# A change to a kernel

A Trainium2 kernel in Tile. Each change is traced through the code before it is run; then its result is given, and at the end why.

## The inputs

From the reference program:

~~~python
D_MODEL = 1024
BATCH = 1
SEQ = 1024
DEPTH = 1
DEC_BATCH = 8
DEC_SEQ = 4
PAST_LEN = 8192
PAGE_SIZE = 128
D_PLE = 256
MIX_A = 512
MIX_B = 512
N_HEADS_A = 4
HEAD_DIM_A = MIX_A // N_HEADS_A
CONV_W = 4
CHUNK_A = 64
S5_GROUP = 16
N_GROUPS_B = MIX_B // S5_GROUP
S5_STATE = 64
EPS = 1e-6
IN_COLS = 3 * MIX_A + 2 * N_HEADS_A + 2 * MIX_B
SPLIT_IDX = (MIX_A, 2 * MIX_A, 3 * MIX_A, 3 * MIX_A + N_HEADS_A,
             3 * MIX_A + 2 * N_HEADS_A, 3 * MIX_A + 2 * N_HEADS_A + MIX_B)
kernel_name = 'hymba_mlstm_s5_decode_step'
_first_inputs = setup_inputs
_narrow_inputs = setup_inputs
~~~

The reference program's inputs, by name, type and shape:

~~~text
x_prompt: float32 [1, 1024, 1024]
x_sample: float32 [8, 4, 1024]
p_prompt: float32 [1, 1, 1024, 256]
p_sample: float32 [1, 8, 4, 256]
state_mlstm_C: float32 [1, 8, 4, 128, 128]
state_mlstm_n: float32 [1, 8, 4, 128]
state_mlstm_m: float32 [1, 8, 4]
state_conv: float32 [1, 8, 3, 512]
state_s5_re: float32 [1, 8, 32, 64]
state_s5_im: float32 [1, 8, 32, 64]
ln_mix: float32 [1, 1024]
w_in: float32 [1, 1024, 2568]
b_igate: float32 [1, 4]
b_fgate: float32 [1, 4]
conv_w: float32 [1, 4, 512]
conv_b: float32 [1, 512]
w_q: float32 [1, 4, 128, 128]
w_k: float32 [1, 4, 128, 128]
w_v: float32 [1, 4, 128, 128]
ln_head: float32 [1, 512]
skip_a: float32 [1, 512]
s5_lam_re: float32 [1, 32, 64]
s5_lam_im: float32 [1, 32, 64]
s5_log_dt: float32 [1, 32, 64]
s5_B_re: float32 [1, 32, 64, 16]
s5_B_im: float32 [1, 32, 64, 16]
s5_C_re: float32 [1, 32, 16, 64]
s5_C_im: float32 [1, 32, 16, 64]
s5_D: float32 [1, 512]
w_glu: float32 [1, 512, 512]
b_glu: float32 [1, 512]
w_out: float32 [1, 1024, 1024]
w_ple: float32 [1, 256, 1024]
ln_ple: float32 [1, 1024]
w_ple_gate: float32 [1, 1024, 1024]
ln_final: float32 [1024]
~~~

## The kernel

This version passes the check below. Parts that the changes do not touch are left out, as marked.

~~~python
from contextlib import ExitStack
import concourse.bass as bass
import concourse.tile as tile
from concourse import mybir
from concourse.masks import make_identity
from concourse._compat import with_exitstack
F32 = mybir.dt.float32
F32R = mybir.dt.float32r
AF = mybir.ActivationFunctionType
ALU = mybir.AluOpType
MUL, ADD, SUB, MAX, MIN = ALU.mult, ALU.add, ALU.subtract, ALU.max, ALU.min
EPS = 1e-6
# ... lines 13 to 20 left out
CH = ((0, 384), (384, 384), (768, 288))
SLOT = 1056
@with_exitstack
def tile_hymba(ctx: ExitStack, tc: tile.TileContext, d: dict, o: list):
    nc = tc.nc
    (y_p, y_s, o_pC, o_pn, o_pm, o_pconv, o_pre, o_pim, o_sC, o_sn, o_sm, o_sconv, o_sre, o_sim) = o
    V, A, G, T = nc.vector, nc.scalar, nc.gpsimd, nc.tensor
    def dma(out, in_):
        nc.sync.dma_start(out, in_)
    def bcast(vec, n, parts=128):
        return bass.AP(tensor=vec.tensor, offset=vec.offset, ap=[[0, parts], [1, n]])
    const = ctx.enter_context(tc.tile_pool(name="const", bufs=1))
    dram = ctx.enter_context(tc.tile_pool(name="dram", bufs=1, space=bass.MemoryType.DRAM))
    ident = const.tile([128, 128], F32, name="ident")
    make_identity(nc, ident)
    mhalf = const.tile([128, 16], F32, name="mhalf")
    G.memset(mhalf, -0.5)
    ebase = const.tile([128, 32], F32, name="ebase")
    G.memset(ebase, E1)
    cols = const.tile([128, 112], F32, name="cols")
    def rsqrt(out, in_, scale, eps, tmp):
        n = in_.shape[-1]
        p = in_.shape[0]
        V.tensor_scalar(tmp, in_, scale, eps, op0=MUL, op1=ADD)
        G.tensor_tensor(out, tmp, mhalf[:p, :n], op=ALU.pow)
    ph1 = ExitStack()
    d_z = dram.tile([8, 128, 1056], F32, name="d_z")
    d_m = dram.tile([8, 128, 1056], F32, name="d_m")
    psum1 = ExitStack()
    psM = psum1.enter_context(tc.tile_pool(name="psM", bufs=3, space=bass.MemoryType.PSUM, reuse_waits="tile"))
    psT = psum1.enter_context(tc.tile_pool(name="psT", bufs=2, space=bass.MemoryType.PSUM, reuse_waits="tile"))
    psS = psum1.enter_context(tc.tile_pool(name="psS", bufs=3, space=bass.MemoryType.PSUM, reuse_waits="tile"))
    def pm(shape, name):
        return psM.tile(shape, F32, tag="mm", name=name)
    def pt(shape, name):
        return psT.tile(shape, F32, tag="tr", name=name)
# ... lines 57 to 64 stand in the diff
    def wtile(src, kk, n, name):
        raw = pw.tile([128, kk, n], F32, tag="wraw", name=f"raw_{name}", bufs=2)
        if isinstance(src, list):
            off = 0
            for s in src:
                w = s.shape[-1]
                dma(raw[:, :, off:off + w], s)
                off += w
        else:
            dma(raw, src)
        hi = pw.tile([128, kk, n], F32R, tag="whi", name=f"hi_{name}", bufs=3)
        lo = pw.tile([128, kk, n], F32R, tag="wlo", name=f"lo_{name}", bufs=3)
        with tc.high_priority():
            A.copy(hi, raw)
            G.tensor_tensor(lo, raw, hi.bitcast(F32), op=SUB)
        return hi, lo
    def mm3(ps, wh, wl, xh, xl, first, last):
        T.matmul(ps, wh, xh, start=first, stop=False)
        T.matmul(ps, wh, xl, start=False, stop=False)
        T.matmul(ps, wl, xh, start=False, stop=last)
    w_in = d["w_in"][0]
    def wcols(c0, n, k0=0, k1=8):
        return w_in[k0 * 128:k1 * 128, c0:c0 + n].rearrange("(k p) m -> p k m", p=128)
    xphase = ExitStack()
    xp = xphase.enter_context(tc.tile_pool(name="xp", bufs=1, side="right", reuse_waits="tile"))
    ln_row = xp.tile([128, 1024], F32, name="ln_row")
    dma(ln_row, bcast(d["ln_mix"], 1024))
    def x_src(i):
        if i < 8:
            return d["x_prompt"][0, i * 128:(i + 1) * 128, :]
        return d["x_sample"].rearrange("b t e -> (b t) e")
    def x_tile(i):
        n = 128 if i < 8 else 32
        xt = xp.tile([128, 1024], F32, tag="xt", name="xt", bufs=3)
        dma(xt[:n], x_src(i))
        xn = xp.tile([128, 1024], F32, tag="xn", name="xn", bufs=2)
# ... lines 101 to 107 left out
        for q in range(2):
# ... lines 109 to 112 left out
            A.copy(hi, tp[:, :, :n])
            V.tensor_tensor(aTl[c][:, 4 * q:4 * q + 4, off:off + n], tp[:, :, :n], hi.bitcast(F32), op=SUB)
    def mtile(hi, lo, evac, name):
        for c, (t0, n) in enumerate(CH):
# ... lines 117 to 119 left out
            with tc.high_priority():
# ... lines 121 to 142 left out
    skp = hcols[:, 4:8]
# ... lines 144 to 150 left out
    mlc1 = mlc
    gates = mlc.tile([128, 8, 9], F32, name="gates")
    G.memset(gates, 0.0)
# ... lines 154 to 157 left out
    def o_half(hh):
# ... lines 159 to 165 left out
        so[hh] = mlc1.tile([128, 8, 256], F32, tag="so", name=f"so{hh}", bufs=1)
        for i in range(9):
# ... lines 168 to 175 left out
            with tc.high_priority():
# ... lines 177 to 185 left out
    s5c = s5x.enter_context(tc.tile_pool(name="s5c", bufs=1, side="right", reuse_waits="tile"))
    s5t = ExitStack()
    s5p = s5t.enter_context(tc.tile_pool(name="s5p", bufs=1, side="right", reuse_waits="tile"))
    def st(n, name):
        return s5c.tile([128, n], F32, name=name)
# ... lines 191 to 193 left out
    G.tensor_tensor(dt, ebase[:, :16], cols[:, 32:48], op=ALU.pow)
    V.tensor_tensor(th, lr, dt, op=MUL)
    G.tensor_tensor(mag, ebase[:, :16], th, op=ALU.pow)
    V.tensor_tensor(th, li, dt, op=MUL)
    kq, rg, t1, t2 = st(16, "kq"), st(16, "rg"), st(16, "t1"), st(16, "t2")
    V.tensor_scalar(kq, th, INV2PI, MAGIC, op0=MUL, op1=ADD)
# ... lines 200 to 206 left out
    A.activation(t1, rg, AF.Sin, scale=0.5)
    V.tensor_tensor(t1, t1, t1, op=MUL)
    V.tensor_scalar(er, t1, -2.0, 1.0, op0=MUL, op1=ADD)
    def normal(r, i):
        V.tensor_tensor(t1, r, r, op=MUL)
        V.tensor_tensor(t2, i, i, op=MUL)
        V.tensor_tensor(t1, t1, t2, op=ADD)
        V.tensor_scalar(t1, t1, -0.5, 1.5, op0=MUL, op1=ADD)
        V.tensor_tensor(r, r, t1, op=MUL)
        V.tensor_tensor(i, i, t1, op=MUL)
    def square(dr, di, r, i):
        V.tensor_tensor(t1, r, r, op=MUL)
        V.tensor_tensor(t2, i, i, op=MUL)
        V.tensor_tensor(dr, t1, t2, op=SUB)
        V.scalar_tensor_tensor(di, r, 2.0, i, op0=MUL, op1=MUL)
# ... lines 222 to 230 left out
    V.tensor_tensor(rho, mag, mag, op=MUL)
    V.tensor_tensor(rho, rho, rho, op=MUL)
    V.tensor_tensor(rho, rho, rho, op=MUL)
# ... lines 234 to 240 left out
    pwr = s5c.tile([128, 16, 9], F32, name="pwr")
    pwi = s5c.tile([128, 16, 9], F32, name="pwi")
# ... lines 243 to 248 left out
    def bc(ap, n):
        return ap.unsqueeze(2).to_broadcast([128, ap.shape[1], n])
# ... lines 251 to 257 left out
    rAr, rAi = s5c.tile([128, 16, 8], F32, name="rAr"), s5c.tile([128, 16, 8], F32, name="rAi")
    rBr, rBi = s5c.tile([128, 16, 16], F32, name="rBr"), s5c.tile([128, 16, 16], F32, name="rBi")
# ... lines 260 to 272 left out
    V.tensor_tensor(den, lr, lr, op=MUL)
    V.tensor_tensor(t1, li, li, op=MUL)
    V.tensor_tensor(den, den, t1, op=ADD)
    V.reciprocal(den, den)
    V.tensor_tensor(t1, xr, lr, op=MUL)
    V.tensor_tensor(t2, ai, li, op=MUL)
    V.tensor_tensor(t1, t1, t2, op=ADD)
    V.tensor_tensor(gr, t1, den, op=MUL)
    V.tensor_tensor(t1, ai, lr, op=MUL)
    V.tensor_tensor(t2, xr, li, op=MUL)
    V.tensor_tensor(t1, t1, t2, op=SUB)
    V.tensor_tensor(gi, t1, den, op=MUL)
    Br = s5p.tile([128, 16, 16], F32, name="Br")
    Bi = s5p.tile([128, 16, 16], F32, name="Bi")
    for t_, s_ in ((Br, "s5_B_re"), (Bi, "s5_B_im")):
        dma(t_, d[s_][0].rearrange("(q g) p c -> (g p) q c", g=2))
    Bbr = s5c.tile([128, 16, 16], F32, name="Bbr")
    Bbi = s5c.tile([128, 16, 16], F32, name="Bbi")
# ... lines 291 to 293 left out
    Bs = s5c.tile([128, 33, 16], F32, name="Bs")
    V.memset(Bs[:, 32, :], 0.0)
    def stack(dst, re, im):
        for g2 in range(2):
            ph = slice(64 * g2, 64 * g2 + 64)
            A.copy(dst(slice(0, 64), g2), re[ph])
            A.copy(dst(slice(64, 128), g2), im[ph])
    stack(lambda ph, g2: Bs[ph, g2:32:2, :], Bbr, Bbi)
    Cr = s5c.tile([128, 16, 16], F32, name="Cr")
    Ci = s5c.tile([128, 16, 16], F32, name="Ci")
    for t_, s_ in ((Cr, "s5_C_re"), (Ci, "s5_C_im")):
        for half in range(2):
# ... lines 306 to 310 left out
            A.copy(t_[:, 8 * half:8 * half + 8, :], tp.rearrange("p (q c) -> p q c", c=16))
    x0r = s5c.tile([128, 8, 16], F32, name="x0r")
    x0i = s5c.tile([128, 8, 16], F32, name="x0i")
    for t_, s_ in ((x0r, "state_s5_re"), (x0i, "state_s5_im")):
        sn_ = s5p.tile([128, 128], F32, tag="cn", name="sn_", bufs=2)
        dma(sn_, d[s_][0].rearrange("b (q g) p -> (b q) (g p)", g=2))
        tp = pt([128, 128], "tpX")
        T.transpose(tp, sn_, ident)
        A.copy(t_.rearrange("p b q -> p (b q)"), tp)
    x0s = s5c.tile([128, 8, 32], F32, name="x0s")
    stack(lambda ph, g2: x0s[ph, :, g2:32:2], x0r, x0i)
    dsel = s5c.tile([128, 16], F32, name="dsel")
# ... lines 323 to 325 left out
    Dt = s5c.tile([128, 8], F32, name="Dt")
# ... lines 327 to 329 left out
    zt = s5p.tile([128, 512], F32, name="zt")
    V.memset(zt, 0.0)
    dK = dram.tile([16, 32, 256], F32, name="dK")
    dma(dK[:, :, 0:128], zt)
    s5t.close()
    s5 = s5x.enter_context(tc.tile_pool(name="s5", bufs=1, side="right", reuse_waits="tile"))
    d_us = [dram.tile([8, 16, 8, 144], F32, name=f"d_us{j}") for j in range(4)]
    d_y = [dram.tile([8, 16, 8, 136], F32, name=f"d_y{j}") for j in range(4)]
    fin = s5c.tile([128, 32], F32, name="fin")
    sfr = s5c.tile([128, 8, 16], F32, name="sfr")
    sfi = s5c.tile([128, 8, 16], F32, name="sfi")
    def s5_x(j):
        hi, lo = wtile(wcols(1544 + 128 * j, 128), 8, 128, f"xs{j}")
        xs = s5c.tile([128, 8, 144], F32, tag="xs", name="xs", bufs=2)
        V.memset(xs[:, 4:8, 0:8], 0.0)
        V.memset(xs[:, 0:4, 136:144], 0.0)
        def evac(c, t0, n, ps):
            n8 = min(n, 1024 - t0)
            A.copy(xs[:, :, 8 + t0 // 8:8 + (t0 + n8) // 8], ps[:, :n8].rearrange("p (k s) -> p s k", s=8))
# ... lines 349 to 355 left out
    def s5_mats(j):
        qs = slice(4 * j, 4 * j + 4)
        wtr = s5.tile([128, 4, 8, 16], F32, tag="wtr", name="wtr")
        wti = s5.tile([128, 4, 8, 16], F32, tag="wti", name="wti")
        u1 = s5.tile([128, 4, 9, 16], F32, tag="u1", name="u1")
        u2 = s5.tile([128, 4, 9, 16], F32, tag="u2", name="u2")
        def p4(ap, n):
            return ap.unsqueeze(3).to_broadcast([128, 4, n, 16])
        def b4(ap, n):
            return ap.unsqueeze(2).to_broadcast([128, 4, n, 16])
        a_r, a_i = p4(pwr[:, qs, 0:8], 8), p4(pwi[:, qs, 0:8], 8)
        cmul(V, wtr, wti, a_r, a_i, b4(Bbr[:, qs], 8), b4(Bbi[:, qs], 8), u1[:, :, :8], u2[:, :, :8])
        WV = []
        for t_, nm in ((wtr, "wvr"), (wti, "wvi")):
            tp = pt([128, 4, 128], "tpW")
            for q in range(4):
                T.transpose(tp[:, q, :], t_[:, q].rearrange("p s c -> p (s c)"), ident)
            w = s5.tile([128, 4, 128], F32, tag=nm, name=nm, bufs=2)
            A.copy(w, tp)
            WV.append(w)
        cs = s5.tile([128, 8, 9, 16], F32, tag="cs", name="cs", bufs=2)
        a_r, a_i = p4(pwr[:, qs], 9), p4(pwi[:, qs], 9)
        c_r, c_i = b4(Cr[:, qs], 9), b4(Ci[:, qs], 9)
        G.tensor_tensor(u1, a_r, c_r, op=MUL)
        G.tensor_tensor(u2, a_i, c_i, op=MUL)
        for g2 in range(2):
            ph = slice(64 * g2, 64 * g2 + 64)
            V.tensor_tensor(cs[0:64, g2:8:2], u1[ph], u2[ph], op=SUB)
        G.tensor_tensor(u1, a_r, c_i, op=MUL)
        G.tensor_tensor(u2, a_i, c_r, op=MUL)
        for g2 in range(2):
            ph = slice(64 * g2, 64 * g2 + 64)
            V.scalar_tensor_tensor(cs[64:128, g2:8:2], u1[ph], -1.0, u2[ph], op0=MUL, op1=SUB)
        kp = pv([128, 2, 128], "kp")
        for gg in range(2):
            for i in range(4):
                g = 4 * gg + i
                T.matmul(kp[32 * i:32 * i + 32, gg, :], Bs[:, 8 * j + g:8 * j + g + 2, :].rearrange("p q c -> p (q c)"),
                         cs[:, g, 0:8, :].rearrange("p t c -> p (t c)"), start=True, stop=True)
        ks = s5.tile([128, 2, 128], F32, tag="ks", name="ks")
        V.tensor_copy(ks, kp)
        for gg in range(2):
            V.scalar_tensor_tensor(ks[:, gg, 0:16], dsel, Dt[:, 2 * j + gg:2 * j + gg + 1], ks[:, gg, 0:16],
                                   op0=MUL, op1=ADD)
        for i in range(4):
            dma(dK[:, 8 * j + i:8 * j + 8:4, 128:256], ks[32 * i:32 * i + 16])
# ... lines 402 to 409 stand in the diff
            return ap.unsqueeze(2).to_broadcast([128, 4, 16, 8])
        def cb(ap):
            return ap.unsqueeze(3).to_broadcast([128, 4, 16, 8])
        cmul(G, rtr, rti, cb(rBr[:, qs]), cb(rBi[:, qs]), fb(rAr[:, qs]), fb(rAi[:, qs]), u3, u4)
        return WV, cs, tz, rtr, rti
    def s5_run(j, mats):
        WV, cs, tz, rtr, rti = mats
        us = s5.tile([128, 8, 144], F32, tag="us", name="us", bufs=1)
        dma(us, d_us[j].rearrange("s c g n -> (s c) g n"))
        y2 = s5.tile([128, 8, 136], F32, tag="y2", name="y2", bufs=1)
        for hh in range(2):
            q0 = 4 * j + 2 * hh
            vr, vi = pv([128, 2, 144], "vr"), pv([128, 2, 144], "vi")
            for v_, w in ((vr, WV[0]), (vi, WV[1])):
                for q in range(2):
                    for g2 in range(2):
                        ph = slice(64 * g2, 64 * g2 + 64)
                        T.matmul(v_[ph, q, :], w[:, 2 * hh + q, ph], us[:, 2 * (2 * hh + q) + g2, :],
                                 start=True, stop=True)
            Rr = rtr[:, 2 * hh:2 * hh + 2].rearrange("p q a b -> p q (a b)")
            Ri = rti[:, 2 * hh:2 * hh + 2].rearrange("p q a b -> p q (a b)")
            w = [s5.tile([128, 2, 128], F32, tag=f"w{i}", name=f"w{i}", bufs=1) for i in range(4)]
            V.tensor_tensor(w[0], vr[:, :, 8:136], Rr, op=MUL)
            V.tensor_tensor(w[1], vi[:, :, 8:136], Ri, op=MUL)
            V.tensor_tensor(w[2], vi[:, :, 8:136], Rr, op=MUL)
            V.tensor_tensor(w[3], vr[:, :, 8:136], Ri, op=MUL)
            A.copy(sfr[:, :, q0:q0 + 2], vr[:, :, 136:144].rearrange("p q b -> p b q"))
            A.copy(sfi[:, :, q0:q0 + 2], vi[:, :, 136:144].rearrange("p q b -> p b q"))
            V.tensor_tensor(w[0], w[0], w[1], op=ADD)
            V.tensor_tensor(w[2], w[2], w[3], op=SUB)
            zr = s5.tile([128, 2, 128], F32, tag="zr", name="zr")
            zi = s5.tile([128, 2, 128], F32, tag="zi", name="zi")
            for z_, w_ in ((zr, w[0]), (zi, w[2])):
                for q in range(2):
                    V.tensor_tensor_scan(z_[:, q, :], rho[:, q0 + q:q0 + q + 1].to_broadcast([128, 128]), w_[:, q, :],
                                         0.0, op0=MUL, op1=ADD)
            xs_ = s5.tile([128, 4, 137], F32, tag="xs_", name="xs_", bufs=2)
            G.memset(xs_[:, :, 8], 0.0)
            G.tensor_copy(xs_[:, :, 0:8], x0s[:, :, 2 * q0:2 * q0 + 4].rearrange("p b g -> p g b"))
            v = [s5.tile([128, 2, 128], F32, tag=f"w{i}", name=f"v{i}", bufs=1) for i in range(4)]
            V.tensor_tensor(v[0], zr, Rr, op=MUL)
            V.tensor_tensor(v[1], zi, Ri, op=MUL)
            G.tensor_tensor(v[2], zr, Ri, op=MUL)
            G.tensor_tensor(v[3], zi, Rr, op=MUL)
            for g2 in range(2):
                ph = slice(64 * g2, 64 * g2 + 64)
                V.tensor_tensor(xs_[0:64, g2:4:2, 9:137], v[0][ph], v[1][ph], op=SUB)
                V.tensor_tensor(xs_[64:128, g2:4:2, 9:137], v[2][ph], v[3][ph], op=ADD)
            A.copy(fin[:, 2 * q0:2 * q0 + 4], xs_[:, :, 136])
            for q in range(2):
                qi = 2 * hh + q
                ps = pv([128, 2, 136], "py")
                for g2 in range(2):
                    g = 2 * qi + g2
                    T.matmul(ps[:, g2, :], tz[:, g, :], us[:, g, 0:136], start=True, stop=False)
                    T.matmul(ps[:, g2, :], cs[:, g, 1:9, :].rearrange("p t c -> p (t c)"), xs_[:, 2 * q + g2, 0:136],
                             start=False, stop=True)
                sq = s5.tile([128, 2, 136], F32, tag="sq", name="sq", bufs=2)
                A.activation(sq, ps, AF.Square)
                V.scalar_tensor_tensor(sq, sq, 1.0 / GC, ps, op0=ADD, op1=MUL)
                A.activation(sq, sq, AF.Tanh, scale=GK * GC)
                V.scalar_tensor_tensor(y2[:, 2 * qi:2 * qi + 2, :], sq, 1.0, ps, op0=ADD, op1=MUL)
        for t in range(8):
            dma(d_y[j][:, :, t, :].rearrange("g c n -> c g n"), y2[16 * t:16 * t + 16])
    def s5_final():
        a4r = pwr[:, :, 4].unsqueeze(1).to_broadcast([128, 8, 16])
        a4i = pwi[:, :, 4].unsqueeze(1).to_broadcast([128, 8, 16])
        f1 = s5c.tile([128, 8, 16], F32, name="f1")
        f2 = s5c.tile([128, 8, 16], F32, name="f2")
        for t_, p_, q_, op in ((sfr, x0r, x0i, SUB), (sfi, x0i, x0r, ADD)):
            V.tensor_tensor(f1, a4r, p_, op=MUL)
            V.tensor_tensor(f2, a4i, q_, op=MUL)
            V.tensor_tensor(f1, f1, f2, op=op)
            V.tensor_tensor(t_, t_, f1, op=ADD)
# ... lines 484 to 490 stand in the diff
        T.transpose(tp, fin, ident)
        ob = s5c.tile([32, 128], F32, name="ob2")
        A.copy(ob, tp)
        dma(o_pre[0, 0], ob[:, 0:64])
        dma(o_pim[0, 0], ob[:, 64:128])
    for j in range(4):
        s5_x(j)
    for j in range(4):
        mats = s5_mats(j)
        s5_run(j, mats)
    s5_final()
    s5x.close()
    def z_tile(c0, idx, name):
        hi, lo = wtile(wcols(c0, 128), 8, 128, name)
        def evac(c, t0, n, ps):
            tz_ = pw.tile([128, 384], F32, tag="ztmp", name="ztmp", bufs=2)
            A.activation(tz_[:, :n], ps[:, :n], AF.Tanh, scale=0.5)
            V.scalar_tensor_tensor(tz_[:, :n], tz_[:, :n], 1.0, ps[:, :n], op0=ADD, op1=MUL)
            dma(d_z[idx, :, t0:t0 + n], tz_[:, :n])
        mtile(hi, lo, evac, name)
    o_half(0)
    colv = mlc.tile([128, 4, 32], F32, name="colv")
    scol = mlc.tile([32, 4, 4], F32, name="scol")
    senm = mlc.tile([128, 1], F32, name="senm")
    d_row = dram.tile([2, 4, 8, 128], F32, name="d_row")
    d_srow = dram.tile([3, 4, 32], F32, name="d_srow")
    cmask = mlc.tile([128, 128], F32, name="cmask")
    gx = ExitStack()
    gp_ = gx.enter_context(tc.tile_pool(name="gatep", bufs=1, reuse_waits="tile"))
    def gt_(shape, name):
        return gp_.tile(shape, F32, name=name)
    G.memset(cmask, 0.0)
    G.affine_select(out=cmask, in_=cmask, pattern=[[1, 128]], compare_op=ALU.is_ge, fill=NEG, base=0,
                    channel_multiplier=-1)
    fx = gates[:, 4:8, :]
    na, uu, zz, ww, pp = (gt_([128, 4, 9], n) for n in ("na", "uu", "zz", "ww", "pp"))
    V.scalar_tensor_tensor(na, fx, -1.0, fx, op0=MUL, op1=MIN)
    A.activation(uu, na, AF.Exp)
    V.tensor_scalar(zz, uu, 2.0, None, op0=ADD)
    V.reciprocal(zz, zz)
    V.tensor_tensor(zz, zz, uu, op=MUL)
    V.tensor_tensor(ww, zz, zz, op=MUL)
# ... lines 533 to 535 left out
    V.scalar_tensor_tensor(pp, pp, 1.0, zz, op0=ADD, op1=MUL)
    lf = gt_([128, 4, 9], "lf")
    V.tensor_scalar(lf, fx, 0.0, None, op0=MIN)
# ... lines 539 to 543 left out
    tp = pt([32, 2, 128], "tpr")
# ... lines 545 to 561 left out
    dma(o_pm[0, 0].unsqueeze(1), mc[:, 8:9])
    mp = gt_([32, 1], "mp")
    dma(mp, mc[:, 0:8])
    V.tensor_scalar(M_, M_, mp, None, op0=MAX)
    V.tensor_tensor(m_, M_, bb_, op=ADD)
    nM = gt_([32, 2, 128], "nM")
    V.tensor_scalar(nM[:, 0, :], M_, -1.0, None, op0=MUL)
    A.activation(nM[:, 1, :], M_, AF.Exp, scale=-1.0, bias=mp)
    dma(d_row.rearrange("x h c t -> (h c) x t"), nM)
# ... lines 571 to 573 left out
    A.activation(wl_, g_, AF.Exp, bias=nML)
    A.activation(en_, m_, AF.Exp, scale=-1.0)
    tp = pt([128, 3, 32], "tpk")
    for i, t_ in enumerate((g_, wl_, en_)):
        T.transpose(tp[:, i, :], t_, ident[:32, :32])
    V.tensor_copy(colv[:, 0:3], tp)
# ... lines 580 to 583 left out
    tp = pt([4, 2, 32], "tps")
    for i in range(2):
        T.transpose(tp[:, i, :], gs[:, i, :], ident[:32, :32])
    V.tensor_copy(sr, tp)
    rs1, rs2 = gt_([4, 8, 4], "rs1"), gt_([4, 8, 4], "rs2")
    V.memset(rs1, 1.0)
    V.memset(rs1[:, :, 0:1], 0.0)
    V.memset(rs2, 0.0)
    V.memset(rs2[:, :, 0:1], NEG)
    m0 = gt_([4, 8], "m0")
    dma(m0, d["state_mlstm_m"][0].rearrange("b h -> h b"))
    sb, sg, sM, sm_ = (gt_([4, 8, 4], n) for n in ("sb", "sg", "sM", "sm_"))
    def fl(ap):
        return ap.rearrange("p b t -> p (b t)")
    V.tensor_tensor_scan(fl(sb), fl(rs1), sr[:, 1, :], 0.0, op0=MUL, op1=ADD)
    V.tensor_tensor(fl(sg), sr[:, 0, :], fl(sb), op=SUB)
    V.tensor_tensor_scan(fl(sM), fl(rs2), fl(sg), NEG, op0=ADD, op1=MAX)
    m0b = m0.unsqueeze(2).to_broadcast([4, 8, 4])
    V.tensor_tensor(sM, sM, m0b, op=MAX)
    V.tensor_tensor(sm_, sM, sb, op=ADD)
    smo = gt_([4, 8], "smo")
    V.tensor_copy(smo, sm_[:, :, 3])
    dma(o_sm[0].rearrange("b h -> h b"), smo)
    srw = gt_([4, 3, 32], "srw")
    sx1, sx2, swl = gt_([4, 8, 4], "sx1"), gt_([4, 8, 4], "sx2"), gt_([4, 8, 4], "swl")
    V.tensor_scalar(srw[:, 0, :], fl(sM), -1.0, None, op0=MUL)
    V.tensor_tensor(sx1, m0b, sM, op=SUB)
    A.activation(srw[:, 1, :], fl(sx1), AF.Exp)
    A.activation(srw[:, 2, :], fl(sm_), AF.Exp, scale=-1.0)
    dma(d_srow.rearrange("x h t -> h x t"), srw)
    V.tensor_tensor(sx2, sg, sM[:, :, 3:4].to_broadcast([4, 8, 4]), op=SUB)
    A.activation(swl, sx2, AF.Exp)
    tp = pt([32, 2, 4], "tpq")
    T.transpose(tp[:, 0, :], fl(sg), ident[:4, :4])
    T.transpose(tp[:, 1, :], fl(swl), ident[:4, :4])
    V.tensor_copy(scol[:, 0:2, :], tp)
    dma(senm, d_srow[2].rearrange("h t -> (h t)").unsqueeze(1))
# ... lines 621 to 628 stand in the diff
        for k2 in range(2):
            wg.append(wtile([d["w_glu"][0][256 * k2:256 * k2 + 256, :].rearrange("(k p) m -> p k m", p=128)], 2, 512, f"wg{k2}"))
        for c, (t0, n) in enumerate(CG):
            k0 = 8 + t0 // 8
            last = n > 256
            yb = ml.tile([128, 4, 8, 32], F32, tag="yb", name="yb", bufs=1)
            if last:
                ysb = ml.tile([128, 4, 4, 8], F32, tag="ysb", name="ysb", bufs=1)
            for j in range(4):
                src = d_y[j].rearrange("g c t n -> (g c) t n")
                dma(yb[:, j, :, 0:32], src[:, :, k0:k0 + 32])
                if last:
                    dma(ysb[:, j], src[:, 0:4, 0:8])
            def views(j):
                out = [(0, 256, yb[:, j, :, 0:32].rearrange("p t n -> p n t"), 8)]
# ... lines 644 to 651 stand in the diff
                    A.activation(h_, v, AF.Copy, scale=0.5)
                    V.scalar_tensor_tensor(yl[:, j, off:off + m].rearrange("p (n t) -> p n t", t=t), v, 0.5,
                                           h_.bitcast(F32), op0=MUL, op1=SUB)
            for j in range(4):
                ps = pm([128, 288], "ps_g")
                for k in range(4):
                    hi, lo = wg[k // 2]
                    mm3(ps[:, :n], hi[:, k % 2, 128 * j:128 * j + 128], lo[:, k % 2, 128 * j:128 * j + 128],
                        yh[:, k, :n], yl[:, k, :n], k == 0, k == 3)
                zg = ml.tile([128, 288], F32, tag="zg", name="zg", bufs=2)
                dma(zg[:, :n], d_z[4 + j, :, t0:t0 + n])
                tg = ml.tile([128, 288], F32, tag="tg", name="tg", bufs=2)
                A.activation(tg[:, :n], ps[:, :n], AF.Tanh, scale=0.5, bias=bgl[:, j:j + 1])
                for off, m, v, t in views(j):
                    tv = tg[:, off:off + m].rearrange("p (n t) -> p n t", t=t)
                    V.scalar_tensor_tensor(tv, tv, 1.0, v, op0=ADD, op1=MUL)
                V.scalar_tensor_tensor(tg[:, :n], tg[:, :n], 0.125, zg[:, :n], op0=MUL, op1=MUL)
                dma(d_m[4 + j, :, t0:t0 + n], tg[:, :n])
    ml2 = ExitStack()
    mlc = ml2.enter_context(tc.tile_pool(name="mlc2", bufs=1, side="right", reuse_waits="tile"))
    wq = mlc.tile([128, 4, 128], F32, name="wq")
    wk = mlc.tile([128, 4, 128], F32, name="wk")
    wv = mlc.tile([128, 4, 128], F32, name="wv")
    for t_, nm in ((wq, "w_q"), (wk, "w_k"), (wv, "w_v")):
        dma(t_, d[nm][0].rearrange("h p e -> p h e"))
    SC = 128.0 ** -0.5
    Gm = mlc.tile([128, 4, 128], F32, name="Gm")
    scT = mlc.tile([128, 4, 24], F32, name="scT")
    gy = ExitStack()
    gq_ = gy.enter_context(tc.tile_pool(name="gq", bufs=1, side="right", reuse_waits="tile"))
    scr = gq_.tile([24, 512], F32, name="scr")
    dma(scr, d["state_conv"][0].rearrange("b j e -> (b j) e"))
    tp = pt([128, 4, 24], "tpv")
    for h in range(4):
        T.transpose(tp[:, h, :], scr[:, 128 * h:128 * h + 128], ident[:24, :24])
    V.tensor_copy(scT, tp)
    for h in range(4):
        tp = pt([128, 2, 128], "tpw")
        T.transpose(tp[:, 0, :], wq[:, h, :], ident)
        T.transpose(tp[:, 1, :], wk[:, h, :], ident)
        wT = gq_.tile([128, 2, 128], F32, tag="wT", name="wT", bufs=2)
        A.copy(wT, tp)
        gps = pv([128, 128], "gps")
        T.matmul(gps, wT[:, 0, :], wT[:, 1, :], start=True, stop=True)
        A.mul(Gm[:, h, :], gps, SC)
    gy.close()
    mx = ExitStack()
    ml = mx.enter_context(tc.tile_pool(name="ml", bufs=1, side="right", reuse_waits="tile"))
    xsm = mlc.tile([128, 4, 8, 7], F32, name="xsm")
    xcs = mlc.tile([128, 4, 32], F32, name="xcs")
    pcn = mlc.tile([128, 4, 27], F32, name="pcn")
# ... lines 703 to 709 stand in the diff
            A.copy(xm[:, 3 + t0:3 + t0 + n8], ps[:, :n8])
            if c == 2:
                V.tensor_copy(xsm[:, h, :, 3:7], ps[:, 256:288].rearrange("p (b t) -> p b t", t=4))
        V.tensor_copy(xsm[:, h, :, 0:3], scT[:, h, :].rearrange("p (b j) -> p b j", j=3))
        mtile(hi, lo, evac, "xm")
# ... lines 715 to 721 stand in the diff
        A.activation(tt_, xc, AF.Tanh)
        V.scalar_tensor_tensor(xc, tt_, 1.0, xc, op0=ADD, op1=MUL)
        a_ = ml.tile([128, 2, 8, 4], F32, tag="csm", name="csm", bufs=2)
        A.activation(a_[:, 0], xsm[:, h, :, 0:4], AF.Identity, bias=cvb[:, h:h + 1], scale=cvw[:, h:h + 1])
        for j in range(1, 4):
            V.scalar_tensor_tensor(a_[:, 0], xsm[:, h, :, j:j + 4], cvw[:, 4 * j + h:4 * j + h + 1], a_[:, 0],
                                   op0=MUL, op1=ADD)
        A.activation(a_[:, 1], a_[:, 0], AF.Tanh)
        V.scalar_tensor_tensor(xcs[:, h, :].rearrange("p (b t) -> p b t", t=4), a_[:, 1], 1.0, a_[:, 0],
# ... lines 731 to 788 stand in the diff
                        V.scalar_tensor_tensor(Cn, Cst, dcb[:, cc, 127:128], ups, op0=MUL, op1=ADD)
                    Cst = Cn
                s2 = slice(2 * c2, 2 * c2 + 2)
                V.tensor_copy(qn[:, s2], nps[:, :, 128])
# ... lines 793 to 809 stand in the diff
        A.mul(fo, fps, SC)
        dma(o_pC[0, 0, h], fo[:, 0:128])
        V.tensor_copy(pnc[:, h:h + 1], fo[:, 128:129])
    def lnorm(hs, qn, enm, p, n):
        w_ = [ml.tile([128, n], F32, tag=f"ln{i}", name=f"ln{i}", bufs=2) for i in range(5)]
        V.scalar_tensor_tensor(w_[0], qn, -1.0, qn, op0=MUL, op1=MAX)
        V.tensor_tensor(w_[0], w_[0], enm, op=MAX)
        V.reciprocal(w_[0], w_[0])
        st_ = ml.tile([128, n, 6], F32, tag="bst", name="bst", bufs=2)
        mv = ml.tile([128, n, 2], F32, tag="bmv", name="bmv", bufs=2)
        for c in range(n):
            V.bn_stats(st_[:, c, :], hs[:, c, :])
        for c in range(n):
            V.bn_aggr(mv[:, c, :], st_[:, c, :])
        V.scalar_tensor_tensor(w_[1], w_[0], 0.25, w_[0], op0=MUL, op1=MUL)
        V.tensor_tensor(w_[1], w_[1], mv[:, :, 1], op=MUL)
        rsqrt(w_[2], w_[1], 1.0, EPS, w_[3])
        V.scalar_tensor_tensor(w_[2], w_[0], 0.5, w_[2], op0=MUL, op1=MUL)
        V.scalar_tensor_tensor(w_[4], mv[:, :, 0], -1.0, w_[2], op0=MUL, op1=MUL)
        for c in range(n):
            A.activation(hs[:, c, :], hs[:, c, :], AF.Identity, bias=w_[4][:, c:c + 1], scale=w_[2][:, c:c + 1])
    bmask = mlc.tile([32, 8], F32, name="bmask")
    G.memset(bmask, 1.0)
    smask = mlc.tile([32, 4, 32], F32, name="smask")
    G.memset(smask, 0.0)
    for base_, pat, cm in ((0, [[-4, 8]], 1), (3, [[4, 8]], -1)):
        G.affine_select(out=bmask, in_=bmask, pattern=pat, compare_op=ALU.is_ge, fill=0.0, base=base_,
                        channel_multiplier=cm)
    for base_, pat, cm in ((0, [[0, 4], [-4, 8], [0, 4]], 1), (3, [[0, 4], [4, 8], [0, 4]], -1),
                           (0, [[0, 4], [4, 8], [1, 4]], -1)):
        v = smask.rearrange("p h (b t) -> p h b t", t=4)
        G.affine_select(out=v, in_=v, pattern=pat, compare_op=ALU.is_ge, fill=NEG, base=base_,
                        channel_multiplier=cm)
    smb = mlc.tile([32, 4, 32], F32, name="smb")
    dma(smb, d_srow[0].unsqueeze(0).to_broadcast([32, 4, 32]))
    sdc = mlc.tile([128, 4, 32], F32, name="sdc")
    dma(sdc, d_srow[1].unsqueeze(0).to_broadcast([128, 4, 32]))
    V.tensor_tensor(smb, smb, smask, op=ADD)
    V.tensor_tensor(smb, smb, scol[:, 0, :].unsqueeze(2).to_broadcast([32, 4, 32]), op=ADD)
    A.activation(smb, smb, AF.Exp)
    shs = mlc.tile([128, 1, 129], F32, name="shs")
    snc = mlc.tile([128, 8, 4], F32, name="snc")
    def sample_head(h):
# ... lines 853 to 855 left out
        qT = ml.tile([128, 32], F32, tag="sqT", name="sqT")
        kT = ml.tile([128, 32], F32, tag="skT", name="skT")
        A.copy(qT, qk[:, 0, :])
        A.mul(kT, qk[:, 1, :], SC)
        kv = pv([32, 2, 128], "skv")
        xv = ml.tile([128, 32], F32, tag="sxv", name="sxv")
# ... lines 862 to 864 left out
        kw = ml.tile([32, 128], F32, tag="skw", name="skw")
        V.tensor_scalar(kw, kv[:, 0, :], scol[:, 1, h:h + 1], SC, op0=MUL, op1=MUL)
        v1 = ml.tile([32, 129], F32, tag="sv1", name="sv1")
        V.memset(v1[:, 128:129], 1.0)
        A.copy(v1[:, 0:128], kv[:, 1, :])
        sps = pv([32, 32], "ssps")
        T.matmul(sps, kT, qT, start=True, stop=True)
        sd = ml.tile([32, 32], F32, tag="ssd", name="ssd")
        V.tensor_tensor(sd, smb[:, h, :], sps, op=MUL)
        qm = ml.tile([128, 8, 36], F32, tag="sqm", name="sqm")
# ... lines 875 to 877 left out
        c0 = ml.tile([128, 8, 129], F32, tag="sc0", name="sc0", bufs=1)
        dma(c0[:, :, 0:128], d["state_mlstm_C"][0, :, h].rearrange("b k v -> k b v"))
        V.tensor_copy(c0[:, :, 128], n0c.rearrange("p (b h) -> p h b", h=4)[:, h, :])
        nps = pv([32, 129], "snps")
        T.matmul(nps, sd, v1, start=True, stop=False)
        qf = qm.rearrange("p b x -> p (b x)")
        for b in range(8):
            T.matmul(nps, qf[:, 32 * b:32 * b + 32], c0[:, b, :], start=False, stop=b == 7)
        A.copy(shs[32 * h:32 * h + 32, 0, :], nps)
        dl = sdc[:, h, :].rearrange("p (b t) -> p b t", t=4)[:, :, 3:4]
        G.tensor_tensor(c0, c0, dl.to_broadcast([128, 8, 129]), op=MUL)
        for b0, nb in ((0, 3), (3, 3), (6, 2)):
            ups = pv([128, 3, 129], "sups")
            vm = ml.tile([32, 3, 129], F32, tag="svm", name="svm", bufs=2)
            G.tensor_tensor(vm[:, :nb], v1.unsqueeze(1).to_broadcast([32, nb, 129]),
                            bmask[:, b0:b0 + nb].unsqueeze(2).to_broadcast([32, nb, 129]), op=MUL)
            T.matmul(ups[:, :nb, :], kw, vm[:, :nb], start=True, stop=True)
            V.tensor_tensor(c0[:, b0:b0 + nb, :], c0[:, b0:b0 + nb, :], ups[:, :nb, :], op=ADD)
        dma(o_sC[0, :, h].rearrange("b k v -> k b v"), c0[:, :, 0:128])
        V.tensor_copy(snc[:, :, h], c0[:, :, 128])
    def sample_end():
        for t_, n, dst in ((snc.rearrange("p b h -> p (b h)"), 32, o_sn[0].rearrange("b h k -> (b h) k")),
                           (pnc, 4, o_pn[0, 0])):
            tp = pt([n, 128], "tpn")
            T.transpose(tp, t_, ident)
            ob = ml.tile([32, 128], F32, tag="sob", name="sob", bufs=1)
            A.copy(ob[:n], tp)
            dma(dst, ob[:n])
        tp = pt([27, 4, 128], "tpcv")
        for h in range(4):
            T.transpose(tp[:, h, :], pcn[:, h, :], ident)
        ob = ml.tile([27, 512], F32, tag="qd", name="cob", bufs=2)
        A.copy(ob, tp.rearrange("p h e -> p (h e)"))
        dma(o_sconv[0].rearrange("b j e -> (b j) e"), ob[0:24])
        dma(o_pconv[0, 0], ob[24:27])
        hs = shs[:, :, 0:128]
        V.scalar_tensor_tensor(hs[:, 0, :], sos, 1.0, hs[:, 0, :], op0=ADD, op1=MUL)
        lnorm(hs, shs[:, 0, 128:129], senm, 128, 1)
        tp = pt([128, 4, 32], "tpsh")
        T.transpose(tp.rearrange("p h t -> p (h t)"), hs[:, 0, :], ident)
        zt = ml.tile([128, 4, 32], F32, tag="szt", name="szt")
        dma(zt, d_z[0:4, :, 1024:1056].rearrange("h p t -> p h t"))
        sk = ml.tile([128, 4, 32], F32, tag="ssk", name="ssk")
        for h in range(4):
            G.tensor_scalar(sk[:, h, :], xcs[:, h, :], skp[:, h:h + 1], None, op0=MUL)
            V.scalar_tensor_tensor(sk[:, h, :], tp[:, h, :], lnh[:, h:h + 1], sk[:, h, :], op0=MUL, op1=ADD)
        G.tensor_tensor(sk, sk, zt, op=MUL)
        dma(d_m[0:4, :, 1024:1056].rearrange("h p t -> p h t"), sk)
    for h in range(4):
# ... lines 927 to 932 stand in the diff
    glu()
    mx.close()
    ml2.close()
    ph1.close()
    pA.close()
    psum1.close()
    ph2 = ctx.enter_context(ExitStack())
    pW = ph2.enter_context(tc.tile_pool(name="pW", bufs=1, reuse_waits="tile"))
    pH = ph2.enter_context(tc.tile_pool(name="pH", bufs=1, reuse_waits="tile"))
    ps2 = ph2.enter_context(tc.tile_pool(name="ps2", bufs=1, space=bass.MemoryType.PSUM, reuse_waits="tile"))
    d_h = dram.tile([1056, 1024], F32, name="d_h")
    def wload(src, k, nm):
        raw = pW.tile([128, 1024], F32, tag="Wraw", name="Wraw", bufs=2)
        dma(raw, src[128 * k:128 * k + 128, :])
        hi = pW.tile([128, 1024], F32R, tag="Whi", name=f"{nm}h{k}", bufs=8)
        lo = pW.tile([128, 1024], F32R, tag="Wlo", name=f"{nm}l{k}", bufs=8)
        A.copy(hi, raw)
        (V if k % 2 else G).tensor_tensor(lo, raw, hi.bitcast(F32), op=SUB)
        return hi, lo
    def rows_of(i):
        return 128 if i < 8 else 32
    hTh = [pH.tile([128, 8, rows_of(i)], F32R, name=f"hTh{i}") for i in range(9)]
    hTl = [pH.tile([128, 8, rows_of(i)], F32R, name=f"hTl{i}") for i in range(9)]
    a2 = ExitStack()
    pX = a2.enter_context(tc.tile_pool(name="pX", bufs=1, side="right", reuse_waits="tile"))
    Wo = [wload(d["w_out"][0], k, "wo") for k in range(8)]
    def out_tile(i):
        n = rows_of(i)
        t0 = 128 * i
        xt = pX.tile([128, 1024], F32, tag="xt2", name="xt2", bufs=2)
        dma(xt[:n], x_src(i))
        mh = pX.tile([128, 8, 128], F32R, tag="mh", name="mh", bufs=2)
        mlo = pX.tile([128, 8, 128], F32R, tag="mlo", name="mlo", bufs=2)
        mt = pX.tile([128, 8, 128], F32, tag="mt", name="mt", bufs=2)
        dma(mt[:, :, :n], d_m[:, :, t0:t0 + n].rearrange("k p t -> p k t"))
        A.copy(mh[:, :, :n], mt[:, :, :n])
        G.tensor_tensor(mlo[:, :, :n], mt[:, :, :n], mh[:, :, :n].bitcast(F32), op=SUB)
        for q in range(2):
            cs = slice(512 * q, 512 * q + 512)
# ... lines 972 to 979 left out
        for q in range(2):
# ... lines 981 to 984 left out
            A.copy(hi, tp[:, :, :n])
# ... lines 986 to 989 left out
    pG = ph2.enter_context(tc.tile_pool(name="pG", bufs=1, side="right", reuse_waits="tile"))
    Wg = [wload(d["w_ple_gate"][0], k, "wg") for k in range(8)]
    Wp = []
    for k in range(2):
# ... lines 994 to 997 left out
        A.copy(hi, raw)
        V.tensor_tensor(lo, raw, hi.bitcast(F32), op=SUB)
# ... lines 1000 to 1002 left out
    V.tensor_scalar(lnp, lnp, 0.5, None, op0=MUL)
    lnf = pG.tile([128, 1024], F32, name="lnf")
    dma(lnf, bcast(d["ln_final"], 1024))
    def gate_tile(i):
# ... lines 1007 to 1012 left out
        tp = ps2.tile([128, 2, 128], F32, tag="tr2", name="tr2", bufs=2)
# ... lines 1014 to 1017 left out
        A.copy(ph[:, :, :n], tp[:, :, :n])
# ... lines 1019 to 1023 left out
        for q in range(2):
            cs = slice(512 * q, 512 * q + 512)
# ... lines 1026 to 1035 left out
        for q in range(2):
            cs = slice(512 * q, 512 * q + 512)
            V.scalar_tensor_tensor(e_t[:n, cs], eps_[q][:n], sc[:n, 3:4], lnp[:n, cs], op0=MUL, op1=MUL)
        for q in range(2):
            cs = slice(512 * q, 512 * q + 512)
# ... lines 1041 to 1053 left out
        for q in range(2):
            cs = slice(512 * q, 512 * q + 512)
# ... lines 1056 to 1084 left out
~~~

## The check

Each version is built for the chip and then run in the instruction-level simulator with its race detector on. The run must end, and the outputs must be finite and agree with the reference within bounds. A version can fail by a data race, a semaphore race, a deadlock, NaN or inf, wrong values, a read of memory that it has not written, or a refusal by the build. The simulator fills memory that was never written with NaN and refuses most reads of bytes that still belong to an earlier tile. Tile gives a tile its slot at its first write; tiles of one tag take their slots in the order in which the code first writes them, while other ready work may be reordered; a deadlock over slots is found when the kernel is built. The race detector takes semaphore waits and drains, with what follows from them, as order. Queue order serves between TensorE's matmuls and transposes, except in the row-tile case below; on another engine it does not order a compute instruction's write after an earlier compute instruction's read, whatever the distance. It also counts as data races, when nothing orders them, two engines on one PSUM bank and 32-partition quadrant, reads included; two matmuls from different row tiles of one tiling mode into one bank and quadrant; and two Pool instructions in which different Q7 cores both read or both write the same 16 partitions, the cores being counted from each operand's start partition. A wait on an engine's compute instruction covers its earlier compute instructions. Most reads of SBUF or PSUM bytes last written under another tensor's name are refused, padding included.

## Change 1, to the kernel above

~~~diff
--- before.py
+++ after.py
@@ -57,8 +57,8 @@
     def pv(shape, name):
         return psS.tile(shape, F32, tag="sm", name=name)
     pA = ExitStack()
+    pa = pA.enter_context(tc.tile_pool(name="pa", bufs=1, reuse_waits="tile"))
     pw = pA.enter_context(tc.tile_pool(name="pw", bufs=1, reuse_waits="tile"))
-    pa = pA.enter_context(tc.tile_pool(name="pa", bufs=1, reuse_waits="tile"))
     mlc = pA.enter_context(tc.tile_pool(name="mlc", bufs=1, reuse_waits="tile"))
     aTh = [pa.tile([128, 8, n], F32R, name=f"aTh{c}") for c, (_, n) in enumerate(CH)]
     aTl = [pa.tile([128, 8, n], F32R, name=f"aTl{c}") for c, (_, n) in enumerate(CH)]
@@ -402,8 +402,8 @@
         tz = s5.tile([128, 8, 128], F32, tag="tz", name="tz", bufs=2)
         for s in range(8):
             dma(tz[16 * s:16 * s + 16], dK[:, 8 * j:8 * j + 8, 16 + 16 * s:144 + 16 * s])
-        rtr = s5.tile([128, 4, 16, 8], F32, tag="rtr", name="rtr", bufs=2)
-        rti = s5.tile([128, 4, 16, 8], F32, tag="rti", name="rti", bufs=2)
+        rtr = s5.tile([128, 4, 16, 8], F32, tag="rtr", name="rtr", bufs=1)
+        rti = s5.tile([128, 4, 16, 8], F32, tag="rti", name="rti", bufs=1)
         u3 = s5.tile([128, 4, 16, 8], F32, tag="u1", name="u3")
         u4 = s5.tile([128, 4, 16, 8], F32, tag="u2", name="u4")
         def fb(ap):
@@ -484,7 +484,7 @@
         for t_, dst in ((sfr, o_sre), (sfi, o_sim)):
             tp = pt([128, 128], "tpf")
             T.transpose(tp, t_.rearrange("p b q -> p (b q)"), ident)
-            ob = s5c.tile([128, 128], F32, tag="ob", name="ob", bufs=2)
+            ob = s5c.tile([128, 128], F32, tag="ob", name="ob", bufs=1)
             A.copy(ob, tp)
             dma(dst[0].rearrange("b (q g) p -> (b q) (g p)", g=2), ob)
         tp = pt([32, 128], "tpg")
@@ -621,8 +621,6 @@
     gx.close()
     for j in range(4):
         z_tile(2056 + 128 * j, 4 + j, f"zs{j}")
-    for j in range(4):
-        z_tile(512 + 128 * j, j, f"zm{j}")
     CG = ((0, 256), (256, 256), (512, 256), (768, 288))
     def glu():
         wg = []
@@ -644,8 +642,8 @@
                 if last:
                     out.append((256, 32, ysb[:, j].rearrange("p t b -> p b t"), 4))
                 return out
-            yh = ml.tile([128, 4, 288], F32R, tag="xm", name="yh", bufs=2)
-            yl = ml.tile([128, 4, 288], F32R, tag="xc", name="yl", bufs=2)
+            yh = ml.tile([128, 4, 288], F32R, tag="xc", name="yh", bufs=2)
+            yl = ml.tile([128, 4, 288], F32R, tag="ctmp", name="yl", bufs=1)
             for j in range(4):
                 for off, m, v, t in views(j):
                     h_ = yh[:, j, off:off + m].rearrange("p (n t) -> p n t", t=t)
@@ -703,7 +701,7 @@
     pnc = mlc.tile([128, 4], F32, name="pnc")
     def mtile_xm(h):
         hi, lo = wtile(wcols(128 * h, 128), 8, 128, f"xm{h}")
-        xm = ml.tile([128, 1027], F32, tag="xm", name="xm", bufs=2)
+        xm = mlc1.tile([128, 1027], F32, tag="xm", name="xm", bufs=2)
         V.memset(xm[:, 0:3], 0.0)
         def evac(c, t0, n, ps):
             n8 = min(n, 1024 - t0)
@@ -715,7 +713,7 @@
         V.tensor_copy(pcn[:, h, 0:24].rearrange("p (b j) -> p b j", j=3), xsm[:, h, :, 4:7])
         V.tensor_copy(pcn[:, h, 24:27], xm[:, 1024:1027])
         xc = ml.tile([128, 1024], F32, tag="xc", name="xc", bufs=2)
-        tt_ = ml.tile([128, 1024], F32, tag="xw", name="ctmp", bufs=1)
+        tt_ = ml.tile([128, 1024], F32, tag="ctmp", name="ctmp", bufs=1)
         A.activation(xc, xm[:, 0:1024], AF.Identity, bias=cvb[:, h:h + 1], scale=cvw[:, h:h + 1])
         for j in range(1, 4):
             V.scalar_tensor_tensor(xc, xm[:, j:j + 1024], cvw[:, 4 * j + h:4 * j + h + 1], xc, op0=MUL, op1=ADD)
@@ -731,58 +729,55 @@
                                op0=ADD, op1=MUL)
         return xm, xc
     def mlstm(h, xm, xc):
-        nmb = ml.tile([128, 8, 128], F32, tag="nmb", name="nmb")
-        dcb = ml.tile([128, 8, 128], F32, tag="dcb", name="dcb")
-        for t_, x in ((nmb, 0), (dcb, 1)):
-            dma(t_, d_row[x, h].unsqueeze(0).to_broadcast([128, 8, 128]))
-        G.tensor_tensor(nmb, nmb, cmask.unsqueeze(1).to_broadcast([128, 8, 128]), op=ADD)
-        qp = ml.tile([128, 1024], F32, tag="qp", name="qp")
+        Cst = None
         for t in range(2):
+            sl = slice(512 * t, 512 * t + 512)
+            gc = 8 * h + 4 * t
+            nmb = ml.tile([128, 4, 128], F32, tag="nmb", name="nmb", bufs=2)
+            dcb = ml.tile([128, 4, 128], F32, tag="dcb", name="dcb", bufs=2)
+            for t_, x in ((nmb, 0), (dcb, 1)):
+                dma(t_, d_row[x, h, 4 * t:4 * t + 4].unsqueeze(0).to_broadcast([128, 4, 128]))
+            G.tensor_tensor(nmb, nmb, cmask.unsqueeze(1).to_broadcast([128, 4, 128]), op=ADD)
+            qp = ml.tile([128, 512], F32, tag="qp", name="qp", bufs=2)
             ps = pv([128, 512], "qps")
-            T.matmul(ps, Gm[:, h, :], xc[:, 512 * t:512 * t + 512], start=True, stop=True)
-            A.copy(qp[:, 512 * t:512 * t + 512], ps)
-        v1 = ml.tile([128, 8, 129], F32, tag="v1", name="v1")
-        V.memset(v1[:, :, 128:129], 1.0)
-        xw = ml.tile([128, 8, 128], F32, tag="xw", name="xw")
-        for t in range(2):
+            T.matmul(ps, Gm[:, h, :], xc[:, sl], start=True, stop=True)
+            A.copy(qp, ps)
+            v1 = ml.tile([128, 4, 129], F32, tag="v1", name="v1", bufs=2)
+            V.memset(v1[:, :, 128:129], 1.0)
+            xw = ml.tile([128, 4, 128], F32, tag="xw", name="xw", bufs=2)
             ps = pv([128, 4, 128], "vps")
             for c in range(4):
                 cc = 4 * t + c
                 T.matmul(ps[:, c, :], xm[:, 3 + 128 * cc:131 + 128 * cc], wv[:, h, :], start=True, stop=True)
-            A.copy(v1[:, 4 * t:4 * t + 4, 0:128], ps)
+            A.copy(v1[:, :, 0:128], ps)
             tp = pt([128, 4, 128], "tpxc")
             for c in range(4):
                 cc = 4 * t + c
                 T.transpose(tp[:, c, :], xc[:, 128 * cc:128 * cc + 128], ident)
-            wcol = colv[:, 1, 8 * h + 4 * t:8 * h + 4 * t + 4]
-            V.tensor_tensor(xw[:, 4 * t:4 * t + 4, :], tp, wcol.unsqueeze(2).to_broadcast([128, 4, 128]), op=MUL)
-        Cst = None
-        for t in range(2):
-            sl = slice(4 * t, 4 * t + 4)
+            V.tensor_tensor(xw, tp, colv[:, 1, gc:gc + 4].unsqueeze(2).to_broadcast([128, 4, 128]), op=MUL)
             sp = pv([128, 4, 128], "sps")
             for c in range(4):
                 cc = 4 * t + c
-                T.matmul(sp[:, c, :], xc[:, 128 * cc:128 * cc + 128], qp[:, 128 * cc:128 * cc + 128],
+                T.matmul(sp[:, c, :], xc[:, 128 * cc:128 * cc + 128], qp[:, 128 * c:128 * c + 128],
                          start=True, stop=True)
             sd = ml.tile([128, 4, 128], F32, tag="sd", name="sd", bufs=2)
             for c in range(4):
-                cc = 4 * t + c
-                A.activation(sd[:, c, :], nmb[:, cc, :], AF.Exp, bias=colv[:, 0, 8 * h + cc:8 * h + cc + 1])
+                A.activation(sd[:, c, :], nmb[:, c, :], AF.Exp, bias=colv[:, 0, gc + c:gc + c + 1])
             V.tensor_tensor(sd, sd, sp, op=MUL)
             qd = ml.tile([128, 4, 128], F32, tag="qd", name="qd", bufs=2)
-            G.tensor_tensor(qd, qp[:, 512 * t:512 * t + 512].rearrange("p (c x) -> p c x", x=128), dcb[:, sl, :], op=MUL)
-            hs = ml.tile([128, 4, 128], F32, tag="hs", name="hs", bufs=1)
+            G.tensor_tensor(qd, qp.rearrange("p (c x) -> p c x", x=128), dcb, op=MUL)
+            hs = ml.tile([128, 4, 128], F32, tag="hs", name="hs", bufs=2)
             qn = ml.tile([128, 4], F32, tag="qn", name="qn", bufs=2)
             for c2 in range(2):
                 nps = pv([128, 2, 129], "nps")
                 for c in range(2):
-                    cc = 4 * t + 2 * c2 + c
-                    T.matmul(nps[:, c, :], sd[:, 2 * c2 + c, :], v1[:, cc, :], start=True, stop=Cst is None)
+                    cc = 2 * c2 + c
+                    T.matmul(nps[:, c, :], sd[:, cc, :], v1[:, cc, :], start=True, stop=Cst is None)
                     if Cst is not None:
-                        T.matmul(nps[:, c, :], qd[:, 2 * c2 + c, :], Cst, start=False, stop=True)
+                        T.matmul(nps[:, c, :], qd[:, cc, :], Cst, start=False, stop=True)
                     ups = pv([128, 129], "ups")
                     T.matmul(ups, xw[:, cc, :], v1[:, cc, :], start=True, stop=True)
-                    Cn = ml.tile([128, 129], F32, tag="Cst", name="Cst", bufs=2)
+                    Cn = ml.tile([128, 129], F32, tag="Cst", name="Cst", bufs=3)
                     if Cst is None:
                         V.tensor_copy(Cn, ups)
                     else:
@@ -793,17 +788,17 @@
                 V.scalar_tensor_tensor(hs[:, s2, :], so[h // 2][:, 4 * t + 2 * c2:4 * t + 2 * c2 + 2,
                                                                 128 * (h % 2):128 * (h % 2) + 128],
                                        1.0, nps[:, :, 0:128], op0=ADD, op1=MUL)
-            lnorm(hs, qn, colv[:, 2, 8 * h + 4 * t:8 * h + 4 * t + 4], 128, 4)
+            lnorm(hs, qn, colv[:, 2, gc:gc + 4], 128, 4)
             tp = pt([128, 4, 128], "tph")
             for c in range(4):
                 T.transpose(tp[:, c, :], hs[:, c, :], ident)
             sk = ml.tile([128, 512], F32, tag="sk", name="sk", bufs=1)
-            G.tensor_scalar(sk, xc[:, 512 * t:512 * t + 512], skp[:, h:h + 1], None, op0=MUL)
+            G.tensor_scalar(sk, xc[:, sl], skp[:, h:h + 1], None, op0=MUL)
             V.scalar_tensor_tensor(sk, tp.rearrange("p c x -> p (c x)"), lnh[:, h:h + 1], sk, op0=MUL, op1=ADD)
             zt = ml.tile([128, 512], F32, tag="zt", name="zt", bufs=1)
-            dma(zt, d_z[h, :, 512 * t:512 * t + 512])
+            dma(zt, d_z[h, :, sl])
             G.tensor_tensor(sk, sk, zt, op=MUL)
-            dma(d_m[h, :, 512 * t:512 * t + 512], sk)
+            dma(d_m[h, :, sl], sk)
         fps = pv([128, 129], "fps")
         T.matmul(fps, wk[:, h, :], Cst, start=True, stop=True)
         fo = ml.tile([128, 129], F32, tag="fo", name="fo", bufs=1)
@@ -927,6 +922,8 @@
         if h == 2:
             o_half(1)
         xm, xc = mtile_xm(h)
+        with tc.high_priority(offset=-600):
+            z_tile(512 + 128 * h, h, f"zm{h}")
         mlstm(h, xm, xc)
         sample_head(h)
     sample_end()
~~~

### Trace

1. The diff, in order:
 - `pa` and `pw` swap opening order, so their addresses change.
 - `rtr`, `rti` go from two slots to one (2048 bytes per slot).
 - `ob` in `s5_final` goes from two slots to one.
 - The `zm` loop of `z_tile` leaves its place before `glu`.
 - `yh` moves from tag "xm" to "xc". `yl` moves from "xc" to "ctmp" with one slot.
 - `xm` moves from pool `ml` to `mlc1`, still two slots.
 - - `tt_` moves from tag "xw" to "ctmp".
 - `mlstm` merges its loops into one `t` loop, with half-size `nmb`, `dcb`, `qp`, `v1`, `xw` in two slots. `hs` gets two slots and `Cst` three.
 - `lnorm`, `sk` and the `d_z`/`d_m` slices are respelled with `gc` and `sl`.
 - `z_tile(512 + 128 * h, h, ...)` runs per head under `high_priority(offset=-600)`.

2. Pool order. All three pools are entered on `pA` and closed together by `pA.close()`. No tile handle depends on the address. The later `pW` reuses these bytes, and each of its tiles is written by `dma` or `A.copy` before it is read. The swap is neutral.

3. `rtr`/`rti` in one slot. Are the tables of group j overwritten while `s5_run(j)` still reads them? The loop is `mats = s5_mats(j)` then `s5_run(j, mats)`. Every reader of tables 0 (`Rr`, `Ri` in `w` and `v`) stands before the first write of tables 1, which is `cmul(G, rtr, ...)` in the next `s5_mats`. None of those readers needs anything from group 1. The release is a plain wait, with no cycle.

4. `ob` in one slot. Trip 0: `A.copy(ob, tp)`, then `dma(dst...)`. Trip 1's copy waits for that DMA. Nothing else holds it. `ob2` is another name.

5. `mlc1` is the first `mlc`, saved by `mlc1 = mlc` before `mlc` is rebound to "mlc2". Its pool stays open until `pA.close()`, after `glu()`. Printed tags there are `so`, `gates`, `colv` and the like; no other "xm" shows. `xm` is [128, 1027] F32, 4108 bytes, 8216 for two. Columns 0:3 come from `V.memset`, and 3:1027 from the three `evac` calls: 384 + 384 + 256 = 1024. The last read, `xm[:, 3 + 128*cc : 131 + 128*cc]` at cc = 7, ends at 1027. All bytes are written.

6. Space with that growth, in the S5 phase.
 - `const` shows 512 + 64 + 128 + 448 = 1152.
 - `pa` is 2 × 8 × 1056 × 4 = 67584.
 - `pw`, if the hidden `o_half` weights are no larger than 4096 per tile, is 8 × 4096 + 3072 = 35840.
 - `mlc` is about 8192 (`so`) + 8216 + about 1600 = 18000.
 - `s5c` is about 27000.
 - `s5` is wtr/wti 4096 + u1/u2 4608 + wv 8192 + cs 9216 + ks 1024 + tz 8192 + rtr/rti 4096 + us 4608 + y2 4352 + w 4096 + zr/zi 2048 + xs_ 4384 + sq 2176 = 61088.
 - Sum is about 210700. The Trainium skill's SBUF page gives about 208 KiB usable, 212992. The margin is about 2 KiB, with several tiles in left-out lines.
 The net growth here is 8216 − 4096 − 512 = 3608. The printed tiles fit, but the total is not exact.

7. Space in the head phase. The left side is about 122600 and `mlc2` about 12600. In `ml`:
 - xc 9216, ctmp 4608, nmb/dcb 8192, qp 4096, v1 4128, xw 4096: 34336.
 - sd/qd 8192, hs 4096, Cst 1548, sk/zt 4096, fo 516: 18448.
 - glu's zg/tg/yb/ysb 9216, and sample and small tiles about 12500.
 That is about 74500, so about 209700 in all. It fits on the same estimate. Under the old text this `ml` was about 2 KiB larger and `mlc` 8 KiB smaller.

8. `mlstm` indices at h = 0, t = 0: `gc` = 0, `d_row[x, 0, 0:4]` is [4, 128], and the broadcast [128, 4, 128] matches `nmb`. At t = 1: `gc` = 4, `sl` = 512:1024. At h = 3, t = 1: `gc` = 28 and `gc:gc + 4` ends at 32, the width of `colv`. Score chunk c uses `xc` at cc = 4t + c and `qp` at c; `qp` came from `xc[:, sl]`, so the same 128 tokens meet.

9. Does a stale `cc` survive in the unchanged line `dcb[:, cc, 127:128]`? `cc` is now `2 * c2 + c`, 0 to 3, and `dcb` has four chunks for this half. `v1`, `xw`, `sd` and `qd` all use the same local index. At t = 1, c2 = 0, c = 0 it reads `dcb[:, 0]`, global chunk 4, as before. `v1` column 128 is set by `V.memset(v1[:, :, 128:129], 1.0)` in each half.

10. The recurrence. `Cst = None` sits before the loop, so the state passes from chunk 3 to chunk 4. `qd @ Cst` is issued before `Cst = Cn`. Three slots cover the new state and the old one; eight states run per head, and `fps` reads the last.

11. PSUM. `nps` is 2 × 129 × 4 = 1032 bytes, one bank. Column group 0 finishes (`stop=True`) before group 1 starts, so clearing bits costs nothing. "sm" has three slots in the order qps, vps, sps, nps, ups, ups, nps, ups, ups. While `nps` is held only single `ups` tiles cycle, so a slot always returns. The next half's `qps` waits for an `ups` reader that depends on nothing later. PSUM total is 3 + 2 + 3 = 8 banks, unchanged.

12. `tt_` and `glu`. Tag "ctmp" holds 4096 for `tt_` and 4 × 288 × 4 = 4608 for `yl`. In `glu`, chunk c + 1 writes `yl` after the four `j` groups of chunk c have issued their `mm3`. Those matmuls need only `wg` and chunk c. For c = 3, views cover 256 + 32 = 288 columns. No wait closes a ring.

13. Moved `z_tile`. Is `d_z[h]` written before `dma(zt, d_z[h, :, sl])`? The call stands before `mlstm(h, xm, xc)`, so the DRAM dependency is a true write-then-read whatever the priority. `sample_end` reads `d_z[0:4, :, 1024:1056]` after all four calls, and chunk (768, 288) writes up to 1056.

14. Can low priority deadlock? `z_tile(h)` needs "wraw", "whi", "wlo", "mm" and "ztmp". `mlstm` uses "sm", "tr" and `ml` tags, so its wait on `d_z` holds nothing `z_tile` needs. At h = 2, `o_half(1)` writes `so` in one slot and waits for `mlstm(1)`, which waits on `z_tile(1)`. `z_tile(1)` comes earlier in the "mm" and weight rings, so it gets its slots first. `xm` of head h + 1 has a second slot. No cycle appears. `offset` itself is builder behaviour not printed.

15. Weighing. No race, index or ring fault was found. The riskiest new access is `zt` reading `d_z[h]` after the deferred tile, closed by the call preceding `mlstm` in code. The remaining danger is the tight SBUF total with unseen tiles, which would be a build refusal. The forecast is a pass.

Verdict before the run: it passes the check (chance of passing: 80 in 100).

### Result

The version passed the check.

## Why change 1 passed

A near version produced NaN or inf:

~~~text
NonfiniteError: d_z_70 has 65536 nan elements, 100%
~~~

From that version to this one:

~~~diff
--- before.py
+++ after.py
@@ -923,7 +923,8 @@
             o_half(1)
         xm, xc = mtile_xm(h)
+        with tc.high_priority(offset=-600):
+            z_tile(512 + 128 * h, h, f"zm{h}")
         mlstm(h, xm, xc)
         sample_head(h)
-        z_tile(512 + 128 * h, h, f"zm{h}")
     sample_end()
     glu()
~~~

The easiest place to break was the deferred `z_tile`. `mlstm(h, xm, xc)` reads DRAM with `dma(zt, d_z[h, :, sl])`, and `z_tile` is what writes `d_z[h]`. With the early `zm` loop removed, the only producer is `z_tile(512 + 128 * h, h, f"zm{h}")`, which now stands before `mlstm`. Tile tracks dependencies in traced order, so that write is recorded first. The read then waits for it, and `high_priority(offset=-600)` may delay the work but cannot drop the dependency.

The near version placed the same call after `sample_head(h)`. At that point each `zt` load comes before its writer in code, so nothing makes it wait for the data. Its message fits: one `zt` load takes 128 × 512 = 65536 elements, exactly the count reported as 100% NaN for `d_z_70`. Memory never written is filled with NaN. The message names the tensor but not the instruction, so this load is the likely reader.

The rule comes from the language's dependency tracking and the code's call order. The message confirms what happens without that order.

The trace in hindsight. Step 13 decided it: the call "stands before `mlstm(h, xm, xc)`".

Two side claims are false. Step 2 says each `pW` tile is "written by `dma` or `A.copy`"; `lo` is written by `tensor_tensor`. Step 12 says the matmuls "need only `wg` and chunk c"; `pm` has three slots, so the fourth `ps_g` also waits for an earlier `ps` reader, still without a cycle.

Step 11's "waits for an `ups` reader" guesses which slot is reused. Steps 6 and 7 rest on left-out tile sizes, and step 14 on the hidden `mtile` lines and unprinted `offset` behaviour. The recounted sums 61088, 34336 and 18448 hold. The pass settles the doubts about space and slot deadlock for this build. A chip run is not run.

To carry over. When a producer that fills a DRAM scratch tensor is moved or deferred in Tile, check that its call still precedes, in code order, every load of the bytes it writes. A lower priority keeps the dependency, but a call placed after the reader creates none that protects it.
